# A change to a kernel

A Trainium2 kernel in raw Bass. Each change is traced through the code before it is run; then its result is given, and at the end why.

## The inputs

From the reference program:

~~~python
D_MODEL = 1024
BATCH = 1
SEQ = 512
DEPTH = 1
DEC_BATCH = 8
DEC_SEQ = 4
PAST_LEN = 4096
PAGE_SIZE = 128
HEAD_DIM = D_MODEL // 16
NSA_HEADS = 6
NSA_KV_HEADS = 2
NSA_GROUP = NSA_HEADS // NSA_KV_HEADS
NSA_WIDTH = NSA_HEADS * HEAD_DIM
NSA_KV_WIDTH = NSA_KV_HEADS * HEAD_DIM
CMP_BLOCK = 32
CMP_STRIDE = 16
CMP_HIDDEN = 2 * HEAD_DIM
SLC_BLOCK = 64
SLC_TOP = 8
NSA_WINDOW = 512
FORCE_SCORE = 1.0e4
DIL_PAIRS = ((128, 1), (512, 4), (2048, 16))
DIL_HEADS_PER_PAIR = 2
DIL_HEADS = DIL_HEADS_PER_PAIR * len(DIL_PAIRS)
DIL_WIDTH = DIL_HEADS * HEAD_DIM
POOL_WINDOWS = (2, 4, 8, 16)
POOL_WIDTH = D_MODEL // 4
POOL_GROUP_WIDTH = POOL_WIDTH // len(POOL_WINDOWS)
POOL_BUF = max(POOL_WINDOWS) - 1
MIX_WIDTH = NSA_WIDTH + DIL_WIDTH + POOL_WIDTH
IN_SPLITS = (NSA_WIDTH, 6 * NSA_KV_WIDTH, 3 * NSA_HEADS, 3 * DIL_WIDTH, POOL_WIDTH)
IN_COLS = sum(IN_SPLITS)
D_FF = 2816
Q_BLOCK = 128
NORM_EPS = 1e-6
SCALE = HEAD_DIM ** -0.5
~~~

The reference program's inputs, by name, type and shape:

~~~text
x_prompt: float32 [1, 512, 1024]
x_sample: float32 [8, 4, 1024]
cache_cmp_kv: float32 [1, 320, 128, 2, 2, 64]
cache_slc_kv: float32 [1, 320, 128, 2, 2, 64]
cache_win_kv: float32 [1, 8, 512, 2, 2, 64]
cache_dil0_kv: float32 [1, 8, 128, 2, 2, 64]
cache_dil1_kv: float32 [1, 8, 512, 2, 2, 64]
cache_dil2_kv: float32 [1, 8, 2048, 2, 2, 64]
state_pool: float32 [1, 8, 15, 256]
page_table: int32 [8, 32]
w_in: float32 [1, 1024, 2578]
w_out: float32 [1, 1024, 1024]
norm_gain: float32 [1, 3, 1024]
qk_gain: float32 [1, 6, 64]
ffn_in: float32 [1, 2, 1024, 5632]
ffn_out: float32 [1, 2, 2816, 1024]
cmp_w1: float32 [1, 2, 2048, 128]
cmp_b1: float32 [1, 2, 128]
cmp_w2: float32 [1, 2, 128, 64]
pool_w: float32 [1, 4, 64, 64]
pool_scale: float32 [1, 256]
~~~

## The kernel

This version passes the check below. Parts that the changes do not touch are left out, as marked.

~~~python
from contextlib import ExitStack
import numpy as np
import concourse.bass as bass
from concourse import mybir
F32 = mybir.dt.float32
F32R = mybir.dt.float32r
I32 = mybir.dt.int32
U32 = mybir.dt.uint32
ALU = mybir.AluOpType
ACT = mybir.ActivationFunctionType
AX = mybir.AxisListType
P = 128
D = 1024
KD = D // P
TP, NB, TS = 512, 8, 4
# ... lines 16 to 18 left out
QT_TILES = TP // P
PAGE, PAST = 128, 4096
NPG = PAST // PAGE
HD = 64
# ... lines 23 to 45 left out
IT_SLC, IT_WIN, IT_QB, IT_KB, IT_U, ITEMS = 3, 4, 5, 8, 11, 13
def const_layout():
    at, out = 0, {}
# ... lines 49 to 59 left out
CL, CN = const_layout()
def constants():
    c = np.zeros((P, CN), np.float32)
    def put(name, a):
        at, rows, n = CL[name]
        c[:rows, at:at + n] = a.reshape(rows, n)
# ... lines 66 to 75 left out
    seen = (np.arange(32)[None, None, :] * 16 + 31 <= pos) & (np.arange(32) < 31)[None, None, :]
# ... lines 77 to 92 left out
    last = np.zeros((P, 1))
# ... lines 94 to 107 left out
    for half in range(2):
        s[half * 16 + np.arange(P) // 8, half, np.arange(P)] = 1.0
    return s.reshape(NPG, 2 * P)
def build(nc, I, O):
    ctx = ExitStack()
    with ctx:
# ... lines 114 to 116 left out
        def sem(name):
            return ctx.enter_context(nc.semaphore(name))
# ... lines 119 to 123 left out
        place, at = {}, base
# ... lines 125 to 127 left out
        def put(name, shape, region, off=0, dt=F32):
            return nc.alloc_sbuf_tensor_at(name, shape, dt, offset=place[region] + 4 * off)
        XT = put("XT", [P, KD, T], "XT")
        HN = put("HN", [P, KD * T], "H")
        HNH = put("HNH", [P, KD, T], "H", dt=F32R)
        BIG = put("BIG", [P, 5 * COLS], "BIG")
        HIDH = put("HIDH", [P, BCH, T], "BIG", dt=F32R)
        HIDL = put("HIDL", [P, BCH, T], "BIG", BCH * T, dt=F32R)
        WR = put("WR", [P, 2 * RING * SLOT], "WR")
        WLO = put("WLO", [P, RING, SLOT], "WR", dt=F32R)
        WHI = put("WHI", [P, RING, SLOT], "WR", RING * SLOT, dt=F32R)
        QTR = put("QTR", [P, 11 * TP], "QTR")
        HNL = put("HNL", [P, KD, T], "QTR", dt=F32R)
        CKT = put("CKT", [P, NB, 256], "CKT")
        CV = put("CV", [P, NB, 2, P], "CV")
# ... lines 143 to 147 left out
        B1 = sb("B1", [P, 2])
        W2 = sb("W2", [P, 2, HD])
# ... lines 150 to 162 left out
        QD = sb("QD", [P, 3, NB, 8])
        QN = sb("QN", [P, 11, NS])
# ... lines 165 to 168 left out
        PS = ctx.enter_context(nc.psum_tensor("PS", [P, 8, 512], F32))
        HNk = HN[:, :].rearrange("p (k t) -> p k t", k=KD)
        MIXT = HNk
        MIXH, MIXL = HNL, HNH
        PROJ = BIG[:, :].rearrange("p (t c) -> p t c", t=5)
        QT = QTR[:, :].rearrange("p (m t) -> p m t", m=11)
        RAW = WR[:, 0:RING * SLOT].rearrange("p (s n) -> p s n", s=RING)
        HNF = QTR[:, 0:KD * T].rearrange("p (k t) -> p k t", k=KD)
        HIDF = BIG[:, BCH * T:2 * BCH * T].rearrange("p (n t) -> p n t", n=BCH)
        def const(name):
            at, rows, n = CL[name]
            return CO[0:rows, at:at + n]
        ident, ones = const("ident"), const("ones")
        eps = const("eps")
        RB = GB[:, 0, :, :]
        SQ, SQA = GB[:, 0, :, :], GB[:, 1, :, :]
        ld = {n: sem("ld_" + n) for n in ("const", "cw1", "small", "x", "page", "cw1b", "pieces")}
# ... lines 186 to 192 stand in the diff
        ck_ss, ck_sq, ck_n, ck_t = sem("ck_ss"), sem("ck_sq"), sem("ck_n"), sem("ck_t")
        landed = [sem(f"ring{s}_landed") for s in range(RING)]
        w_hi, w_lo, w_used = sem("w_hi"), sem("w_lo"), sem("w_used")
        rs = [{n: sem(f"rms{r}_{n}") for n in ("sq", "sum", "root", "f", "hi", "lo")} for r in range(3)]
# ... lines 197 to 202 stand in the diff
        po = {n: sem("po_" + n) for n in ("st", "stev", "dl", "mm", "ev")}
        pa = {n: sem("pa_" + n) for n in ("s", "sev", "nb", "exp", "p", "t", "tev", "pv", "oev",
                                          "cs", "cnb", "cexp", "cp")}
        sc = {n: sem("sc_" + n) for n in ("gx", "gm", "s", "mx", "mt", "dg", "bc", "sub", "exp", "sum", "den",
                                          "im", "imt", "pv", "rows", "turn", "ix")}
        sa = {n: sem("sa_" + n) for n in ("pack", "kt", "ktev", "ks", "add", "mx", "mt", "dg", "bc", "sub", "exp", "sum", "pv",
                                          "rev", "ot", "out", "ex")}
        ld_kv = [[sem(f"ld_kv{u}_pair{g}") for g in range(4)] for u in range(3)]
        ld_wd = [sem("ld_wd0"), sem("ld_wd1")]
        wo_ev = sem("wo_ev")
        mx = {n: sem("mix_" + n) for n in ("hi", "lo")}
        y_tr, y_ev, y_out = sem("y_tr"), sem("y_ev"), sem("y_out")
        cpy = sem("state_copies")
        block = ctx.enter_context(nc.Block())
# ... lines 217 to 231 stand in the diff
        QP = VV[:, :, :].rearrange("p a b -> p (a b)")[:, 0:5 * 384].rearrange("p (t g h d) -> p t g h d", t=5, g=3, h=2)
        SQT = GB[:, :, :, :].rearrange("p a b c -> p (a b c)")
        CW1B = WR[:, 0:4096].rearrange("p (v c e) -> p v c e", v=2, c=16)
        PCS = HN[0:32, 0:4096]
        o = 8192
        UT = WR[:, o:o + 1056].rearrange("p (c t) -> p c t", c=2)
        UTS = WR[:, o + 1056:o + 1360].rearrange("p (c b t) -> p c b t", c=2, b=NB)
        PTC = WR[:, o + 1360:o + 2384].rearrange("p (v s n) -> p v s n", v=2, s=8)
        HRW = WR[0:63, 4096 + 3208:4096 + 3464]
        HIDP = WR[:, o + 2384:o + 2512].rearrange("p (q n) -> p q n", q=4)
        PST = WR[0:120, o + 2512:o + 2768]
        CKTP = WR[:, o + 2768:o + 2800]
        CVPZ = WR[:, o + 2800:o + 2928]
        CVP = CVPZ[0:31, :]
        CKP = WR[0:31, o + 2928:o + 3056]
        T1 = BIG[:, 6400:7456].rearrange("p (c t) -> p c t", c=2)
        T2 = BIG[:, 7456:8512].rearrange("p (c t) -> p c t", c=2)
        T1S = BIG[:, 8512:8816].rearrange("p (c b t) -> p c b t", c=2, b=NB)
        T2S = BIG[:, 8816:9120].rearrange("p (c b t) -> p c b t", c=2, b=NB)
        DL = BIG[:, 9120:10144].rearrange("p (c t) -> p c t", c=2)
        DLS = BIG[:, 10144:10208].rearrange("p (c b t) -> p c b t", c=2, b=NB)
        PHD = BIG[:, 10208:10240].rearrange("p (c t) -> p c t", c=2)
        CKPS = BIG[0:31, 10240:10368]
        SB = BIG[:, 0:4608].rearrange("p (u b n) -> p u b n", u=3, b=3)
# ... lines 256 to 261 stand in the diff
        CMX, CDN, CWT = SM[:, 180:186], SM[:, 186:192], SM[:, 192:198]
        MX1 = SM[:, 198:201]
        def section_end(n):
            return -(-(SECTIONS[n][0] + SECTIONS[n][1] * HD) // CG)
        def tile_rows(tt):
            return P if tt < QT_TILES else NS
        def tok(tt):
            return slice(tt * P, tt * P + tile_rows(tt))
        units = []
        s_count = 0
        for i in range(QT_TILES):
            for hq in range(6):
# ... lines 274 to 286 left out
        KV = [WR[:, 0:8192], BIG[:, 0:8192], SAR[:, 24160:32352]]
        W0, W1 = BIG[:, 8192:11520], WR[:, 8192:11264]
        KWIN = [W0[:, 0:1024], W1[:, 0:1024]]
# ... lines 290 to 295 left out
        SCO = VVf[:, 0:336]
        EXS = [VVf[:, 336:672], VVf[:, 672:1008]]
# ... lines 298 to 307 left out
        IMT = CS[:, 1538:1666].rearrange("p (c r) -> p c r", c=2)
        IM = CS[0:64, 1666:1922]
        SCR, M8 = CS[0:64, 1922:1986], CS[0:64, 1986:1994]
        GX = CS[0:NS, 1994:2570].rearrange("p (c n) -> p c n", c=3)
# ... lines 312 to 321 left out
        def cached(b, x):
# ... lines 323 to 327 left out
            n, kk, at = ((4, KWIN, 120), (1, KDL0, 240), (4, KDL1, 248), (4, KDL2, 280))[x - 4]
            q = QA[:, b, :] if x == 4 else QD[:, x - 5, b, :]
            R = 24 if x == 4 else 8
            return [kk[w][:, j * 256:j * 256 + P] for j in range(n)], P, q, [ps[:, at + R * j:at + R * (j + 1)]
                                                                            for j in range(n)]
        def value_tiles(b):
            w, kv, ex = b % 2, KV[b % 3], EXS[b % 2]
# ... lines 335 to 341 left out
            at = lambda t, j: t[:, j * 256 + P:(j + 1) * 256]
# ... lines 343 to 349 left out
        def windows(V, link, u, a, b_, dl, n0, n, head):
            src, dst = u, a
            for step, w in enumerate((2, 4, 8, 16)):
                sh = w // 2
                c, q = step // 2, step % 2
                a_, s_ = dst[:, c:2], src[:, c:2]
                link(V.tensor_tensor(a_[..., w - 1:n], s_[..., w - 1:n], s_[..., w - 1 - sh:n - sh], ALU.add))
                r = slice(q * HD, (q + 1) * HD)
                pw = const("pool_w")[r, c:c + 1]
                if head:
                    hd = const("pool_head")[r, c * 16:(c + 1) * 16]
                    link(V.tensor_tensor(PHD[r, c, :], dst[r, c, n0:n0 + 16], hd, ALU.mult))
                    V.tensor_tensor(dl[r, c, 0:16], PHD[r, c, :], u[r, c, n0:n0 + 16], ALU.subtract)
                    m = n0 + 16
                else:
                    m = n0
                d = dl[r, c][..., m - n0:]
                if head:
                    link(V.tensor_tensor(d, dst[r, c][..., m:n], pw.to_broadcast([HD, n - m]), ALU.mult))
                    ins = V.tensor_tensor(d, d, u[r, c][..., m:n], ALU.subtract)
                else:
                    ins = V.scalar_tensor_tensor(d, dst[r, c][..., m:n], pw, u[r, c][..., m:n], ALU.mult, ALU.subtract)
                if step < 3:
                    link(ins)
                src, dst = dst, (b_ if dst is a else a)
            return ins
        @block.sync
        def _(sp):
# ... lines 378 to 423 left out
            for c in range(NCG):
                n = min(CG, COLS - c * CG)
                for x in range(2):
                    L = L_IN + 2 * c + x
# ... lines 428 to 483 left out
            for c in range(KD):
                L = L_OUT + c
# ... lines 486 to 490 left out
            for tt in range(5):
                R = tile_rows(tt)
                sp.wait_ge(y_ev, 2 * (tt + 1))
                dst = O["y_p"][0, tt * P:(tt + 1) * P, :] if tt < 4 else O["y_s"].rearrange("b t n -> (b t) n")
# ... lines 495 to 499 left out
        def _(pool):
# ... lines 501 to 514 left out
            for name, src, w in (("dil2_s", "cache_dil2_kv", 2048), ("dil1_s", "cache_dil1_kv", 512),
                                 ("win_s", "cache_win_kv", 512), ("dil0_s", "cache_dil0_kv", 128)):
                for b in range(NB):
                    pieces.append((O[name][0, b].rearrange("t x h d -> t (x h d)")[0:w - TS, :],
                                   I[src][0, b].rearrange("t x h d -> t (x h d)")[TS:w, :], copied))
                    copied += w - TS
            pieces.append((O["pool_s"][0][:, 0:15 - TS], I["state_pool"][0][:, TS:15], copied))
            assert len(pieces) == N_COPIES
            for dst, src, before in pieces:
                pool.wait_ge(w_used, 4 + 66 * before // copied)
                pool.dma_start(dst, src).then_inc(cpy, 16)
            n_link = [0]
            def link(ins):
                n_link[0] += 1
                ins.then_inc(p_ch, 1)
                pool.wait_ge(p_ch, n_link[0])
            pool.wait_ge(po["stev"], 1)
            pool.wait_ge(qt_act, ITEMS + 8)
# ... lines 533 to 538 stand in the diff
                        u = (2 * t + h) * 1024
                        row = b * 8 + h * TS + t
                        pool.indirect_dma_start(KV[b % 3][0:SEL7, u:u + 1024], None, slc_rows,
                                                bass.IndirectOffsetOnAxis(ap=IXS[:, row:row + 1], axis=0))\
                            .then_inc(ld_kv[b % 3][t], 16)
# ... lines 544 to 549 stand in the diff
            load_slc(2)
            for b in range(3, NB):
                pool.wait_ge(sa["pv"], b - 2)
                pool.wait_ge(ld_wd[(b - 1) % 2], 64 * ((b - 1) // 2 + 1))
# ... lines 554 to 559 stand in the diff
                mm = pe.matmul(PS[:, 7, s * NB:(s + 1) * NB], SELP[:, s, :], PTF[:, :], start=True, stop=True)
            mm.then_inc(ix, 1)
            pe.wait_ge(ld["x"], 48)
            for k in range(KD):
                if k >= 6:
                    pe.wait_ge(x_ev, k - 5)
                for tt in range(4):
                    pe.transpose(PS[:, k % 6, tt * P:(tt + 1) * P], XIN[:, tt, k * P:(k + 1) * P], ident)
                pe.transpose(PS[:, 6, k * NS:(k + 1) * NS], XIN[0:NS, 4, k * P:(k + 1) * P], ident[0:NS, 0:NS])\
                    .then_inc(x_tr, 1)
            def rms(r):
                if r == 0:
                    pe.wait_ge(ld["const"], 16)
                pe.wait_ge(rs[r]["sq"], 1)
                for hf in range(2):
                    mm = pe.matmul(PS[:, hf, 0:HALF], ones, SQA[:, hf, :], start=True, stop=True)
# ... lines 576 to 637 stand in the diff
                return pe.matmul(out, a[1], b[0], start=False, stop=last)
            def weights(sl, k, n, w):
                return tuple(t[:, sl, k * w + n[0]:k * w + n[1]] for t in (WHI, WLO))
            def halves(hf):
                return slice(hf * HALF, (hf + 1) * HALF)
            def ffn(f):
                pe.sem_inc(ff[f]["free"], 2)
                r = rs[2 * f]
                for blk in range(2):
                    L0 = L_FFN[f] + blk * L_BLOCK
                    e0 = blk * (BCH + KD)
                    def chunk(m, it, step):
                        L, e = L0 + 2 * m, e0 + m
                        pe.wait_ge(ff[f]["free"], it * step + (e + 1))
# ... lines 652 to 699 left out
            for c in range(NCG):
                L = L_IN + 2 * c
# ... lines 702 to 725 left out
            for m in range(ITEMS):
# ... lines 727 to 729 left out
                for tt in range(5):
                    R = tile_rows(tt)
                    src = QP[0:R, tt, m, :, :].rearrange("p h d -> p (h d)") if m < 3 else \
                        PROJ[0:R, tt, pcol[m]:pcol[m] + P]
                    dst = PS[:, 2 * (m % 4), tt * P:(tt + 1) * P] if tt < 4 else PS[:, 2 * (m % 4) + 1, 0:NS]
# ... lines 735 to 812 left out
            mm.then_inc(po["mm"], 1)
            pe.wait_ge(sc["rows"], 1)
            pe.transpose(PS[0:SEL7, 7, 0:64], ROWS.rearrange("p s r -> p (s r)"), ident[0:64, 0:64]).then_inc(sc["turn"], 1)
            pe.wait_ge(pc["n"], 1)
            pe.transpose(PS[:, 2, 0:31], CKP, ident[0:31, 0:31]).then_inc(pc["t"], 1)
            pe.wait_ge(sc["ix"], 1)
            pe.wait_ge(pc["ev2"], 1)
            pe.wait_ge(po["ev"], 4)
            pe.wait_ge(po["stev"], 1)
            def scores(u):
# ... lines 823 to 834 stand in the diff
                for x, b in enumerate(U["br"]):
# ... lines 836 to 845 stand in the diff
                if B >= 2:
                    pe.wait_ge(pa["tev"], B - 1)
                if U["nsa"] and x == 2:
                    pe.wait_ge(pa["cp"], U["i"] + 1)
                    pe.transpose(PS[:, 3 + B % 2, 0:P], SC[:, U["hq"], :], ident).then_inc(pa["t"], 1)
                    return
                pe.wait_ge(pa["p"], U["s0"] + x + 1)
                for y in range(U["i"] + 1 - U["br"][x]["j0"]):
                    mm = pe.transpose(PS[:, 3 + B % 2, y * P:(y + 1) * P], SB[:, u % 3, x, y * P:(y + 1) * P], ident)
                mm.then_inc(pa["t"], 1)
            def values(u, x):
                U = units[u]
                B = 3 * u + x
                if x == 0 and u >= 2:
                    pe.wait_ge(pa["oev"], u - 1)
                pe.wait_ge(pa["tev"], B + 1)
# ... lines 862 to 883 left out
            def keys(b, x):
# ... lines 885 to 896 left out
                if x:
                    tiles, rows, q, dst = cached(b, x - 1)
# ... lines 899 to 919 left out
            def spread(b):
# ... lines 921 to 952 left out
            for oc in range(KD):
                L = L_OUT + oc
# ... lines 955 to 958 left out
                for hf in range(2):
                    for k in range(KD):
                        if oc == 0 and hf == 0:
                            pe.wait_ge(mx["hi"], k + 1)
                            pe.wait_ge(mx["lo"], k + 1)
# ... lines 964 to 967 left out
            rms(2)
            pe.wait_ge(rs[2]["root"], 1)
            ffn(1)
            for tt in range(5):
                R = tile_rows(tt)
                for hf in range(2):
                    x = 2 * tt + hf
                    if x >= 4:
                        pe.wait_ge(y_ev, x - 3)
                    for k in range(4):
                        mm = pe.transpose(PS[0:R, x % 4, k * P:(k + 1) * P], XT[:, 4 * hf + k, tok(tt)], ident)
# ... lines 979 to 984 stand in the diff
            act.dma_start(PT8[:, :], I["page_table"]).then_inc(ld["small"], 16)
            act.dma_start(B1[:, :], I["cmp_b1"][0].rearrange("v e -> e v")).then_inc(ld["small"], 16)
            act.dma_start(W2[:, :, :], I["cmp_w2"][0].rearrange("v e d -> e v d")).then_inc(ld["small"], 16)
            for q in range(2):
                act.dma_start(PW[q * HD:(q + 1) * HD, :, :],
                              I["pool_w"][0].rearrange("(c q) i e -> q i c e", q=2)[q]).then_inc(ld["small"], 16)
            act.dma_start(PSC[:, :], I["pool_scale"][0].rearrange("(c p) -> p c", p=P)).then_inc(ld["small"], 16)
            act.wait_ge(ld["small"], SMALL)
            def lead(L, n, it=0, step=0, shift=0):
# ... lines 994 to 1035 stand in the diff
                    for k in range(KD):
                        act.wait_ge(rs[r]["f"], hf * KD + k + 1)
                        act.activation(HNH[:, k, t], HNF[:, k, t], ACT.Copy).then_inc(rs[r]["hi"], 1)
            def ffn(f, after):
                for blk in range(2):
                    L0 = L_FFN[f] + blk * L_BLOCK
                    e0 = blk * (BCH + KD)
                    def chunk(m, it, step, nxt):
                        e = e0 + m
                        lead(L0 + 2 * m + 2, nxt, it, 2 * step)
                        lead(L0 + 2 * m + 3, nxt, it, 2 * step)
                        act.wait_ge(w_used, it * (2 * step) + (L0 + 2 * m + 1))
                        act.wait_ge(ff[f]["free"], it * step + (e + 1))
                        act.activation(GB[:, e % 2, :, :], PS[:, 4 * (e % 2):4 * (e % 2) + 2, 0:HALF], ACT.Silu)\
                            .then_inc(ff[f]["silu"], 1)
                        act.wait_ge(ff[f]["mul"], it * step + (blk * BCH + m + 1))
# ... lines 1052 to 1075 left out
            for x in range(5 * NCG):
# ... lines 1077 to 1083 left out
                src = PS[0:P, x % 8, 0:n] if tt < 4 else PS[P - NS:P, x % 8, 0:n]
# ... lines 1085 to 1092 left out
            for m in range(ITEMS):
                act.wait_ge(qt_mm, m + 1)
                dst = QT[:, m, :] if m < IT_U else UT[:, m - IT_U, 16:528]
# ... lines 1096 to 1102 left out
            for kv in range(2):
                act.wait_ge(pc["tr"], kv + 1)
                for h in range(2):
                    for s in range(2):
                        src = PS[h * HD:(h + 1) * HD, kv, :].rearrange("p (s u n) -> p s u n", s=8, u=2)[:, :, s, :]
                        last = act.activation(PTC[s * HD:(s + 1) * HD, kv, :, h * 32:(h + 1) * 32], src, ACT.Copy)
# ... lines 1109 to 1125 left out
            def exps(u):
                U = units[u]
# ... lines 1128 to 1132 left out
                for x, b in enumerate(U["br"]):
                    n = (i + 1 - b["j0"]) * P
                    y = x if U["nsa"] else 0
                    last = act.activation(SB[:, u % 3, x, 0:n], SB[:, u % 3, x, 0:n], ACT.Exp,
                                          bias=NBI[:, u % 3, y:y + 1], scale=SCALE, accum_out=DEN[:, u % 3, x:x + 1])
                last.then_inc(pa["exp"], 1)
            def tevac(u):
                U = units[u]
                for x in range(3):
                    B = 3 * u + x
# ... lines 1143 to 1152 left out
            def pack(b, t):
# ... lines 1154 to 1158 left out
                for h in range(2):
                    src = KV[b % 3][0:SEL7, (2 * t + h) * 1024:(2 * t + h + 1) * 1024].rearrange("p (j c) -> p j c", j=4)
# ... lines 1161 to 1178 left out
            def rows_out(b):
                act.wait_ge(sa["pv"], b + 1)
                if b:
                    act.wait_ge(sa["ot"], b)
                act.activation(OSR, PS[0:6, 6, :], ACT.Copy).then_inc(sa["rev"], 1)
                act.activation(OWR, PS[0:24, 7, 0:P], ACT.Copy).then_inc(sa["rev"], 1)
                act.activation(ODR, PS[0:8, 7, P:4 * P], ACT.Copy).then_inc(sa["rev"], 1)
# ... lines 1186 to 1210 left out
            for x in range(1, 10, 2):
                R = tile_rows(x // 2)
                act.wait_ge(y_tr, x + 1)
                act.wait_ge(y_ev, x)
                act.activation(YO[0:R, x // 2, 512:1024], PS[0:R, x % 4, :], ACT.Copy).then_inc(y_ev, 1)
        @block.vector
        def _(dve):
            n_link = [0]
            def link(ins):
                n_link[0] += 1
# ... lines 1221 to 1226 stand in the diff
            V.tensor_scalar(IXC[:, :, :], PS[:, 7, 0:2 * NB].rearrange("p (s b) -> p s b", s=2), 8.0, RIP[:, 0:1],
                            ALU.mult, ALU.add).then_inc(ix, 1)
            for k in range(KD):
                dve.wait_ge(x_tr, k + 1)
                V.tensor_copy(XT[:, k, 0:TP], PS[:, k % 6, :]).then_inc(x_ev, 1)
            V.memset(HIDC[:, :, 255:256], 0.0)
            V.tensor_copy(XT[:, :, TP:T], PS[:, 6, 0:KD * NS].rearrange("p (k t) -> p k t", k=KD)).then_inc(x_ev, 1)
            def square(r, k):
                x = XT[:, k, :].rearrange("p (h t) -> p h t", h=2)
                if k == 0:
                    link(V.tensor_tensor(SQA, x, x, ALU.mult))
                    return
                link(V.tensor_tensor(SQ, x, x, ALU.mult))
                ins = V.tensor_tensor(SQA, SQA, SQ, ALU.add)
                if k < KD - 1:
                    link(ins)
                else:
                    ins.then_inc(rs[r]["sq"], 1)
# ... lines 1245 to 1247 left out
            dve.wait_ge(ld["small"], SMALL)
            def remain(L, n, it=0, step=0):
                sl = L % RING
# ... lines 1251 to 1293 stand in the diff
                dve.wait_ge(ck_sq, 1)
                link(V.reciprocal(SSC, SSC))
                link(V.tensor_tensor(ck3, ck3, SSC.unsqueeze(2).to_broadcast([P, 32, HD]), ALU.mult))
                V.tensor_tensor(ck3, ck3, QG[:, 1:2, :].to_broadcast([P, 32, HD]), ALU.mult).then_inc(ck_n, 1)
            def hn(r):
                if r:
                    dve.wait_ge(rs[r]["root"], 1)
                for hf in range(2):
                    t = slice(hf * HALF, (hf + 1) * HALF)
# ... lines 1303 to 1312 left out
            def ffn(f, after):
                for blk in range(2):
# ... lines 1315 to 1337 left out
                    for oc in range(KD):
# ... lines 1339 to 1343 left out
                        elif after:
                            remain(LO + oc + 2, after)
# ... lines 1346 to 1350 left out
                            ck_squares()
                        if (f, blk, oc) == (0, 0, 3):
                            ck_scale()
# ... lines 1354 to 1360 stand in the diff
            for n in range(4):
                last = V.tensor_copy(CKT[:, 2 * n:2 * n + 2, :], PS[:, 4 + n, :].rearrange("p (b c) -> p b c", b=2))
            hn(1)
            def squares_of(n):
# ... lines 1365 to 1368 left out
                for R, ts in ((P, (0, 2)), (P, (2, 4)), (NS, (4, 5))):
# ... lines 1370 to 1373 left out
                    ins = V.tensor_reduce(SS[0:R, ts[0]:ts[1], off:off + nh], q.rearrange("p (t n d) -> p t n d", t=nt, d=HD),
# ... lines 1375 to 1379 left out
            def scale_by(n):
                c, nh, g, off = SECTIONS[n]
                dve.wait_ge(hn_rt, n + 1)
                for R, ts, nt in ((P, slice(0, 4), 4), (NS, slice(4, 5), 1)):
# ... lines 1384 to 1388 left out
                    if n == 0:
                        for h in range(2):
                            ins = V.tensor_tensor(QP[0:R, ts, :, h, :], x[:, :, 3 * h:3 * h + 3, :],
                                                  gain.to_broadcast([R, nt, 3, HD]), ALU.mult)
                    else:
                        ins = V.tensor_tensor(x, x, gain.to_broadcast([R, nt, nh, HD]), ALU.mult)
# ... lines 1395 to 1406 left out
            for m in range(ITEMS):
                dve.wait_ge(qt_mm, m + 1)
                dst = QN[:, m, :] if m < IT_U else UTS[:, m - IT_U, :, 15:19]
                src = PS[:, 2 * (m % 4) + 1, 0:NS]
                if m >= IT_U:
                    src = src.rearrange("p (b t) -> p b t", b=NB)
# ... lines 1413 to 1416 left out
            for h in range(2):
                r = slice(h * HD, (h + 1) * HD)
                for g in range(3):
                    V.tensor_copy(QA[r, :, (h * 3 + g) * TS:(h * 3 + g + 1) * TS],
                                  QN[r, g, :].rearrange("p (b t) -> p b t", b=NB))
                    ins = V.tensor_copy(QD[r, g, :, h * TS:(h + 1) * TS],
# ... lines 1423 to 1427 left out
            for c in range(3):
                ins = V.tensor_tensor(GX[:, c, :].rearrange("p (b h t) -> p b h t", b=NB, h=6), own,
# ... lines 1430 to 1432 left out
            for c in range(2):
                last = V.tensor_copy(UTS[:, c, :, 0:15], PS[:, 4, c * P:c * P + 120].rearrange("p (b t) -> p b t", b=NB))
# ... lines 1435 to 1549 left out
                        ins = V.tensor_reduce(MX[:, u % 3, x:x + 1], SB[:, u % 3, x, 0:(i + 1 - b["j0"]) * P], AX.X,
                                              ALU.max)
# ... lines 1552 to 1563 left out
                    link(V.tensor_tensor(w[:, 0:2], w[:, 0:2], GT[:, i, U["hq"] * 3 + 1:U["hq"] * 3 + 3], ALU.mult))
# ... lines 1565 to 1579 left out
                    V.tensor_copy(MIXT[r, U["hq"] // 2, c], PS[rh, 5 + u % 2, 0:P]).then_inc(pa["oev"], 1)
# ... lines 1581 to 1706 left out
    arrays, ins, outs = {}, {}, {}
# ... lines 1708 to 1713 left out
        ins[name] = nc.dram_tensor(f"in_{name}", a.shape, mybir.dt.from_np(a.dtype), kind="ExternalInput").ap()
# ... lines 1715 to 1719 left out
~~~

## The check

Each version is built for the chip and then run in the instruction-level simulator with its race detector on. The run must end, and the outputs must be finite and agree with the reference within bounds. A version can fail by a data race, a semaphore race, a deadlock, NaN or inf, wrong values, a read of memory that it has not written, or a refusal by the build. The simulator fills memory that was never written with NaN and refuses most reads of bytes that still belong to an earlier tile.

## Change 1, to the kernel above

~~~diff
--- before.py
+++ after.py
@@ -186,7 +186,6 @@
         d_ch = sem("dve_chain")
         g_rows = [sem("g_rows0"), sem("g_rows1")]
         ix = sem("page_index_steps")
-        cw_parts = sem("cw1_parts")
         x_tr, x_ev = sem("x_tr"), sem("x_ev")
         t_done, ev_act, ev_dve = sem("t_done"), sem("ev_act"), sem("ev_dve")
         m_done, silu_done, w_done, w_copied = sem("m_done"), sem("silu_done"), sem("w_done"), sem("w_copied")
@@ -197,6 +196,7 @@
         ff = [{n: sem(f"ffn{f}_{n}") for n in ("silu", "free", "mul", "hi", "lo")} for f in range(2)]
         pj_mm, pj_ev = sem("pj_mm"), sem("pj_ev")
         hn_ss, hn_rt, qn, p_ch = sem("hn_ss"), sem("hn_rt"), sem("qn"), sem("pool_chain")
+        q_padded = sem("q_padded")
         qt_mm, qt_act, qt_dve = sem("qt_mm"), sem("qt_act"), sem("qt_dve")
         st_cmp, st_out = sem("st_cmp"), sem("st_out")
         pc = {n: sem("pc_" + n) for n in ("tr", "ev", "mm", "rows", "turn", "silu", "w", "ss", "rt", "n", "t", "ev2")}
@@ -217,15 +217,10 @@
         XIN = BIG[:, 0:5 * D].rearrange("p (t n) -> p t n", t=5)
         PB = [t[:, 0:8192].rearrange("p (h n) -> p h n", h=2) for t in (WR, BIG)]
         YO = BIG[:, 0:5 * D].rearrange("p (t n) -> p t n", t=5)
-        PCW = 258
-        CHUNK = 2 * 2 * 2 * PCW
-        PTX = [put(f"PT{n}", [P, 2, 2, 2, PCW], r, at + n % 2 * CHUNK, dt=F32R)
-               for n, (r, at) in enumerate((("BIG", 8192), ("BIG", 8192), ("H", 0), ("H", 0)))]
-        HIDC = BIG[:, 12320:12832].rearrange("p (u n) -> p u n", u=2)
-        CW1H = put("CW1H", [P, 2, 16, P], "QTR", dt=F32R)
-        CW1L = [put("CW1L0", [P, 16, P], "WR", 8192, dt=F32R), put("CW1L1", [P, 16, P], "CKT", dt=F32R)]
-        NCH = 8 * NB
-        CW1 = HN[:, 0:4096].rearrange("p (v c e) -> p v c e", v=2, c=16)
+        PTB = [BIG[:, 8192:12288].rearrange("p (h s n) -> p h s n", h=2, s=8),
+               HN[:, 0:4096].rearrange("p (h s n) -> p h s n", h=2, s=8)]
+        HIDC = BIG[:, 12288:12800].rearrange("p (u n) -> p u n", u=2)
+        CW1 = QTR[:, 0:4096].rearrange("p (v c e) -> p v c e", v=2, c=16)
         SELP = QTR[0:NPG, 4096:4096 + 2 * P].rearrange("p (s m) -> p s m", s=2)
         CK = VV[:, :, :].rearrange("p a b -> p (a b)")[:, 0:2048]
         CKS = CKT[:, :, :].rearrange("p b n -> p (b n)")
@@ -256,6 +251,7 @@
         PTS = BIG[:, 4608:6144].rearrange("p (u n) -> p u n", u=3)
         SC = BIG[:, 11776:12544].rearrange("p (h n) -> p h n", h=6)
         SS = SM[:, 0:110].rearrange("p (t n) -> p t n", t=5)
+        QZ = put("QZ", [P, 2, 12, P], "CKT")
         SSC = SM[:, 110:142]
         SSP = SM[0:31, 142:144]
         MX, DEN, WT, NBI = (SM[:, 144 + 9 * n:153 + 9 * n].rearrange("p (u n) -> p u n", u=3) for n in range(4))
@@ -533,6 +529,20 @@
             pool.wait_ge(qt_dve, ITEMS)
             pool.wait_ge(st_out, 16 * N_STATES)
             windows(nc.gpsimd, link, UT, T1, T2, DL, 16, 528, True).then_inc(po["dl"], 1)
+            def pad_queries(i):
+                if i >= 2:
+                    pool.wait_ge(pa["s"], 18 * (i - 1))
+                    pool.wait_ge(pa["cs"], 2 * (i - 1))
+                for m, item in ((0, 0), (3, IT_QB)):
+                    for h in range(2):
+                        r = slice(h * HD, (h + 1) * HD)
+                        ins = nc.gpsimd.tensor_copy(QZ[r, i % 2, 2 * m + h:2 * m + h + 5:2, :],
+                                                    QT[r, item:item + 3, i * P:(i + 1) * P])
+                ins.then_inc(q_padded, 1)
+            pool.wait_ge(sc["pv"], 1)
+            link(nc.gpsimd.memset(QZ[:, :, :, :], 0.0))
+            for i in range(2):
+                pad_queries(i)
             def load_slc(b):
                 for t in range(TS):
                     for h in range(2):
@@ -544,6 +554,8 @@
             pool.wait_ge(sc["ix"], 1)
             pool.wait_ge(pc["mm"], 1)
             load_slc(0)
+            for i in range(2, QT_TILES):
+                pad_queries(i)
             pool.wait_ge(pa["pv"], 3 * NU)
             pool.wait_ge(pa["oev"], NU)
             load_slc(1)
@@ -554,6 +566,7 @@
                 load_slc(b)
         @block.tensor
         def _(pe):
+            pe.sem_inc(m_done, 4)
             pe.wait_ge(ld["page"], 48)
             pe.wait_ge(ix, 1)
             for s in range(2):
@@ -576,62 +589,67 @@
                 mm.then_inc(rs[r]["sum"], 1)
             pe.wait_ge(x_ev, KD + 1)
             pe.wait_ge(ix, 3)
+            pe.wait_ge(ld["cw1"], 16)
             pe.wait_ge(ld["small"], SMALL)
-            def turn_pieces(X, p):
-                b, kv, q = X // 8, X // 4 % 2, X % 4
-                if X % 8 == 0 and p == 0:
-                    pe.wait_ge(g_rows[b % 2], 32 * (b // 2 + 1))
-                if X >= 2:
-                    pe.wait_ge(ev_dve, 2 * (X - 2) + p + 1)
-                for j in range(2):
-                    c = (4 * q + 2 * j + p) * 256 + kv * P
+            def tr_unit(b, par, kv, j, rows_ready):
+                if rows_ready is not None:
+                    pe.wait_ge(g_rows[par], rows_ready)
+                n = b * 16 + (8 * kv + j + 1)
+                pe.wait_ge(ev_act, n)
+                pe.wait_ge(ev_dve, n)
+                for s in range(2):
                     for half in range(2):
-                        mm = pe.transpose(PS[:, 2 * (X % 2) + p, j * 256 + half * P:j * 256 + (half + 1) * P],
-                                          PB[b % 2][:, half, c:c + P], ident)
+                        c = (2 * j + s) * 256 + kv * P
+                        mm = pe.transpose(PS[:, j % 4, s * 256 + half * P:s * 256 + (half + 1) * P],
+                                          PB[par][:, half, c:c + P], ident)
                 mm.then_inc(t_done, 1)
-            def hidden(X, after):
-                n, kv, q, pt = X // 4, X // 4 % 2, X % 4, PTX[X % 4]
-                pe.wait_ge(ev_dve, 2 * (X + 1))
-                if q == 0 and n >= 2:
-                    pe.wait_ge(silu_done, n - 1)
-                out = PS[:, 4 + n % 2, :].rearrange("p (h m) -> p h m", h=2)
-                for x in range(4):
-                    j, c = x // 2, x % 2
-                    w = 8 * c + 2 * q + j
-                    hi, lo = CW1H[:, kv, w, :], CW1L[kv][:, w, :]
-                    pe.matmul(out, hi, pt[:, 0, j, :, c:c + 256], start=(q == 0 and x == 0), stop=False)
-                    pe.matmul(out, hi, pt[:, 1, j, :, c:c + 256], start=False, stop=False)
-                    mm = pe.matmul(out, lo, pt[:, 0, j, :, c:c + 256], start=False, stop=(q == 3 and x == 3))
-                    if x == 3:
-                        mm.then_inc(m_done, 1)
-                    if x in after:
-                        after[x]()
-            def second(n):
-                kv = n % 2
-                pe.wait_ge(silu_done, n + 1)
-                if n >= 2:
-                    pe.wait_ge(w_copied, n - 1)
+            def hidden(b, kv, h, spread):
+                m = 2 * kv + h
+                pe.wait_ge(ev_act, b * 16 + (4 + 8 * kv + 8))
+                pe.wait_ge(ev_dve, b * 16 + (4 + 8 * kv + 8))
+                pe.wait_ge(silu_done, b * 4 + (m + 1))
+                for c in range(2):
+                    for s in range(8):
+                        mm = pe.matmul(PS[:, 4 + m % 2, 0:255], CW1[:, kv, 8 * c + s, :], PTB[kv][:, h, s, c:c + 255],
+                                       start=(c == 0 and s == 0), stop=(c == 1 and s == 7))
+                        if (c, s) in spread:
+                            spread[(c, s)]()
+                mm.then_inc(m_done, 1)
+            def second(b, m):
+                pe.wait_ge(silu_done, b * 4 + (2 + m + 1))
+                pe.wait_ge(w_copied, b * 4 + (m + 3))
                 for ct in range(2):
-                    for h in range(2):
-                        c = (ct * 2 + h) * HD
-                        mm = pe.matmul(PS[:, 6 + n % 2, c:c + HD], HIDC[:, h, ct * P:(ct + 1) * P], W2[:, kv, :],
-                                       start=True, stop=True)
+                    c = (ct * 4 + m) * HD
+                    mm = pe.matmul(PS[:, 6 + m % 2, c:c + HD], HIDC[:, m % 2, ct * P:(ct + 1) * P], W2[:, m // 2, :],
+                                   start=True, stop=True)
                 mm.then_inc(w_done, 1)
-            pe.wait_ge(cw_parts, 3)
-            for X in range(2):
-                for p in range(2):
-                    turn_pieces(X, p)
-            for X in range(NCH):
-                after = {}
-                if X + 2 < NCH:
-                    after = {2 * p + 1: (lambda X=X, p=p: turn_pieces(X + 2, p)) for p in range(2)}
-                elif X == NCH - 1:
-                    after = {0: lambda: rms(0)}
-                if X >= 4 and X % 4 == 0:
-                    after[2] = lambda X=X: second(X // 4 - 1)
-                hidden(X, after)
-            second(2 * NB - 1)
-            pe.wait_ge(w_copied, 2 * NB)
+            def compress(b, par, count, last):
+                T1u = lambda j: (lambda: tr_unit(b, par, 1, j, None))
+                at = [(0, 1), (0, 4), (0, 7), (1, 2)]
+                hidden(b, 0, 0, {at[n]: T1u(n) for n in range(4)})
+                hidden(b, 0, 1, {**{at[n]: T1u(4 + n) for n in range(4)}, (1, 5): lambda: second(b, 0)})
+                nxt = {} if last else {at[n]: (lambda n=n: tr_unit(b + 1, 1 - par, 0, n, count if n == 0 else None))
+                                       for n in range(4)}
+                hidden(b, 1, 0, {**nxt, (1, 5): lambda: second(b, 1)})
+                if last:
+                    pe.wait_ge(ev_act, 4 + 16 * NB)
+                    pe.wait_ge(ev_dve, 4 + 16 * NB)
+                    rms(0)
+                nxt = {} if last else {at[n]: (lambda n=n: tr_unit(b + 1, 1 - par, 0, 4 + n, None)) for n in range(3)}
+                hidden(b, 1, 1, {**nxt, (1, 5): lambda: second(b, 2)})
+                if not last:
+                    tr_unit(b + 1, 1 - par, 0, 7, None)
+                second(b, 3)
+            for j in range(8):
+                tr_unit(0, 0, 0, j, 32 if j == 0 else None)
+            with pe.Fori(0, NB // 2 - 1) as it:
+                compress(it * 2, 0, it * 32 + 32, False)
+                compress(it * 2 + 1, 1, it * 32 + 64, False)
+            compress(NB - 2, 0, 32 * (NB // 2), False)
+            compress(NB - 1, 1, 0, True)
+            pe.wait_ge(ev_act, 4 + 16 * NB)
+            pe.wait_ge(ev_dve, 4 + 16 * NB)
+            pe.wait_ge(w_copied, 4 + 4 * NB)
             def three(out, a, b, first, last):
                 pe.matmul(out, a[0], b[0], start=first, stop=False)
                 pe.matmul(out, a[0], b[1], start=False, stop=False)
@@ -823,12 +841,12 @@
                 U = units[u]
                 i = U["i"]
                 if U["new"]:
+                    pe.wait_ge(q_padded, i + 1)
                     if i:
                         pe.wait_ge(pa["cp"], i)
                     for hq in range(6):
-                        r = slice(hq // 3 * HD, hq // 3 * HD + HD)
-                        mm = pe.matmul(PS[:, 7, hq * 32:hq * 32 + 31], QT[r, hq % 3, i * P:(i + 1) * P],
-                                       CKTP[r, 0:31], start=True, stop=True)
+                        mm = pe.matmul(PS[:, 7, hq * 32:hq * 32 + 31], QZ[:, i % 2, 2 * (hq % 3) + hq // 3, :],
+                                       CKTP[:, 0:31], start=True, stop=True)
                         if hq % 3 == 2:
                             mm.then_inc(pa["cs"], 1)
                             pe.wait_ge(pa["cs"], 2 * i + hq // 3 + 1)
@@ -836,10 +854,10 @@
                     B = U["s0"] + x
                     if B >= 3:
                         pe.wait_ge(pa["sev"], B - 2)
-                    r = slice(b["h"] * HD, b["h"] * HD + HD)
                     n = (i + 1 - b["j0"]) * P
-                    pe.matmul(PS[:, B % 3, 0:n], QT[r, b["q"], i * P:(i + 1) * P],
-                              QT[r, b["k"], b["j0"] * P:(i + 1) * P], start=True, stop=True).then_inc(pa["s"], 1)
+                    m = 2 * (b["q"] if b["q"] < 3 else b["q"] - IT_QB + 3) + b["h"]
+                    pe.matmul(PS[:, B % 3, 0:n], QZ[:, i % 2, m, :],
+                              QT[:, b["k"], b["j0"] * P:(i + 1) * P], start=True, stop=True).then_inc(pa["s"], 1)
             def turn(u, x):
                 U = units[u]
                 B = 3 * u + x
@@ -979,6 +997,8 @@
                     mm.then_inc(y_tr, 1)
         @block.scalar
         def _(act):
+            act.sem_inc(ev_act, 4)
+            act.sem_inc(silu_done, 2)
             act.dma_start(NG[:, :, :], I["norm_gain"][0].rearrange("r (k p) -> p r k", p=P)).then_inc(ld["small"], 16)
             act.dma_start(QG[:, :, :].rearrange("p a d -> p (a d)"),
                           I["qk_gain"].rearrange("l a d -> l (a d)").to_broadcast([P, 6 * HD])).then_inc(ld["small"], 16)
@@ -994,42 +1014,52 @@
                 sl = L % RING
                 act.wait_ge(landed[sl], it * (4 * step) + 16 * (L // RING + 1))
                 act.activation(WHI[:, sl, 0:n], RAW[:, sl, 0:n], ACT.Copy).then_inc(w_hi, 1)
-            def evac_hi(X, p):
-                act.wait_ge(t_done, 2 * X + p + 1)
-                if X >= 4:
-                    act.wait_ge(m_done, X - 3)
-                for h in range(2):
-                    last = act.activation(PTX[X % 4][p * HD:(p + 1) * HD, 0, :, h, 0:256],
-                                          PS[h * HD:(h + 1) * HD, 2 * (X % 2) + p, :].rearrange("p (j n) -> p j n", j=2),
+            def evac(b, kv, j):
+                n = 8 * kv + j
+                act.wait_ge(t_done, b * 16 + (n + 1))
+                act.wait_ge(m_done, b * 4 + (2 * kv + 2))
+                for s in range(2):
+                    last = act.activation(PTB[kv][s * HD:(s + 1) * HD, 0, j, :], PS[0:HD, j % 4, s * 256:(s + 1) * 256],
                                           ACT.Copy)
                 last.then_inc(ev_act, 1)
-            def silu(n):
-                act.wait_ge(m_done, 4 * (n + 1))
-                if n:
-                    act.wait_ge(w_done, n)
-                act.activation(HIDC[:, :, 0:255], PS[:, 4 + n % 2, :].rearrange("p (h m) -> p h m", h=2)[:, :, 0:255], ACT.Silu,
-                               bias=B1[:, n % 2:n % 2 + 1]).then_inc(silu_done, 1)
+            def silu(b, m):
+                act.wait_ge(m_done, b * 4 + (4 + m + 1))
+                act.wait_ge(w_done, b * 4 + (m + 1))
+                act.activation(HIDC[:, m % 2, 0:255], PS[:, 4 + m % 2, 0:255], ACT.Silu, bias=B1[:, m // 2:m // 2 + 1])\
+                    .then_inc(silu_done, 1)
+            def compress(b, last):
+                for j in range(4):
+                    evac(b, 1, j)
+                silu(b, 0)
+                for j in range(4, 8):
+                    evac(b, 1, j)
+                if last:
+                    lead(0, KD * P)
+                    lead(1, KD * P)
+                silu(b, 1)
+                if not last:
+                    for j in range(4):
+                        evac(b + 1, 0, j)
+                silu(b, 2)
+                if last:
+                    rms(0)
+                if not last:
+                    for j in range(4, 7):
+                        evac(b + 1, 0, j)
+                silu(b, 3)
+                if not last:
+                    evac(b + 1, 0, 7)
             def rms(r):
                 if r == 0:
                     act.wait_ge(ld["const"], 16)
                 act.wait_ge(rs[r]["sum"], 1)
                 act.activation(RB, PS[:, 0:2, 0:HALF], ACT.Sqrt, bias=eps, scale=1.0 / D).then_inc(rs[r]["root"], 1)
-            act.wait_ge(ld["cw1"], 16)
-            for v in range(2):
-                act.activation(CW1H[:, v, :, :], CW1[:, v, :, :], ACT.Copy).then_inc(cw_parts, 1)
-            for X in range(2):
-                for p in range(2):
-                    evac_hi(X, p)
-            for X in range(NCH):
-                if X + 2 < NCH:
-                    for p in range(2):
-                        evac_hi(X + 2, p)
-                elif X == NCH - 1:
-                    lead(0, KD * P)
-                    lead(1, KD * P)
-                    rms(0)
-                if X % 4 == 3:
-                    silu(X // 4)
+            act.sem_inc(w_done, 2)
+            for j in range(8):
+                evac(0, 0, j)
+            with act.Fori(0, NB - 1) as it:
+                compress(it, False)
+            compress(NB - 1, True)
             def parts(r):
                 for hf in range(2):
                     t = slice(hf * HALF, (hf + 1) * HALF)
@@ -1221,6 +1251,8 @@
                 ins.then_inc(d_ch, 1)
                 dve.wait_ge(d_ch, n_link[0])
             V = nc.vector
+            dve.sem_inc(ev_dve, 4)
+            dve.sem_inc(w_copied, 4)
             dve.wait_ge(ld["page"], 48)
             V.tensor_copy(PTF[:, :], PTI[:, :]).then_inc(ix, 1)
             dve.wait_ge(ix, 2)
@@ -1251,43 +1283,52 @@
                 dve.wait_ge(w_hi, it * step + (L + 1))
                 V.tensor_tensor(WLO[:, sl, 0:n], RAW[:, sl, 0:n], WHI[:, sl, 0:n].bitcast(F32), ALU.subtract)\
                     .then_inc(w_lo, 1)
-            def evac_lo(X, p):
-                dve.wait_ge(ev_act, 2 * X + p + 1)
-                for h in range(2):
-                    pt = PTX[X % 4][p * HD:(p + 1) * HD, :, :, h, 0:256]
-                    src = PS[h * HD:(h + 1) * HD, 2 * (X % 2) + p, :].rearrange("p (j n) -> p j n", j=2)
-                    last = V.tensor_tensor(pt[:, 1], src, pt[:, 0].bitcast(F32), ALU.subtract)
+            def evac(b, kv, j):
+                n = 8 * kv + j
+                dve.wait_ge(t_done, b * 16 + (n + 1))
+                dve.wait_ge(m_done, b * 4 + (2 * kv + 2))
+                for s in range(2):
+                    last = V.tensor_copy(PTB[kv][s * HD:(s + 1) * HD, 1, j, :],
+                                         PS[HD:P, j % 4, s * 256:(s + 1) * 256])
                 last.then_inc(ev_dve, 1)
             CKb = CK.rearrange("p (b c n) -> p b c n", b=NB, c=2)
-            def rows_out(n):
-                dve.wait_ge(w_done, n + 1)
-                dst = CV[:, n // 2, :, :] if n % 2 else CKb[:, n // 2, :, :]
-                V.tensor_copy(dst, PS[:, 6 + n % 2, 0:256].rearrange("p (c n) -> p c n", c=2)).then_inc(w_copied, 1)
-            dve.wait_ge(cw_parts, 2)
-            V.tensor_tensor(CW1L[0][:, :, :], CW1[:, 0, :, :], CW1H[:, 0, :, :].bitcast(F32), ALU.subtract)
-            V.tensor_tensor(CW1L[1][:, :, :], CW1[:, 1, :, :], CW1H[:, 1, :, :].bitcast(F32), ALU.subtract).then_inc(cw_parts, 1)
-            dve.wait_ge(cw_parts, 3)
-            for pt in PTX:
-                V.memset(pt[:, :, :, :, 256:PCW].bitcast(F32), 0.0)
-            for X in range(2):
-                for p in range(2):
-                    evac_lo(X, p)
-            for X in range(NCH):
-                if X + 2 < NCH:
-                    for p in range(2):
-                        evac_lo(X + 2, p)
-                if X % 2 and X >= NCH - 16:
-                    square(0, (X + 16 - NCH) // 2)
-                if X == NCH - 1:
+            def rows_out(b, m):
+                dve.wait_ge(w_done, b * 4 + (2 + m + 1))
+                src = PS[:, 6 + m % 2, :].rearrange("p (c q d) -> p c q d", c=2, q=4)[:, :, m, :]
+                dst = CKb if m < 2 else CV[:, :, :, :]
+                h = m % 2
+                bb = bass.ds(b, 1) if not isinstance(b, int) else slice(b, b + 1)
+                V.tensor_copy(dst[:, bb, :, h * HD:(h + 1) * HD].rearrange("p a c d -> p (a c) d"), src)\
+                    .then_inc(w_copied, 1)
+            def compress(b, last):
+                for j in range(8):
+                    evac(b, 1, j)
+                    if last:
+                        square(0, j)
+                rows_out(b, 0)
+                if not last:
+                    for j in range(4):
+                        evac(b + 1, 0, j)
+                rows_out(b, 1)
+                if not last:
+                    for j in range(4, 7):
+                        evac(b + 1, 0, j)
+                else:
                     remain(0, KD * P)
                     remain(1, KD * P)
                     inverse()
-                if X >= 4 and X % 4 == 0:
-                    rows_out(X // 4 - 1)
-            rows_out(2 * NB - 1)
+                rows_out(b, 2)
+                if not last:
+                    evac(b + 1, 0, 7)
+                rows_out(b, 3)
+            for j in range(8):
+                evac(0, 0, j)
+            with dve.Fori(0, NB - 1) as it:
+                compress(it, False)
+            compress(NB - 1, True)
             ck3 = CK.rearrange("p (n d) -> p n d", d=HD)
             def ck_squares():
-                dve.wait_ge(w_copied, 2 * NB)
+                dve.wait_ge(w_copied, 4 + 4 * NB)
                 link(V.tensor_tensor(CKS, CK, CK, ALU.mult))
                 V.tensor_reduce(SSC, CKS.rearrange("p (n d) -> p n d", d=HD), AX.X, ALU.add).then_inc(ck_ss, 1)
             def ck_scale():
@@ -1354,7 +1395,7 @@
                         if f == 0 and blk == 1:
                             dve.wait_ge(ff[f]["free"], 2 + eo + oc + 1)
                             square(1, oc)
-            dve.wait_ge(m_done, NCH)
+            dve.wait_ge(m_done, 4 + 4 * NB)
             hn(0)
             ffn(0, KH * CG)
             dve.wait_ge(ck_t, 1)
~~~

### Trace

1. Hunks in order.
- Semaphore `cw_parts` removed; `q_padded` added.
- Views: `PTX`, `CW1H`, `CW1L`, `NCH` go. New are `PTB[0]` = `BIG[:, 8192:12288]`, `PTB[1]` = `HN[:, 0:4096]`, `HIDC` = `BIG[:, 12288:12800]` and `CW1` = `QTR[:, 0:4096]`.
- `QZ` [P, 2, 12, P] is placed at region "CKT".
- Pool: `memset(QZ)` and `pad_queries(0..3)`, with waits on `sc["pv"]`, `pa["s"]`, `pa["cs"]`.
- PE: `m_done` seeded with 4. `tr_unit` uses banks 0-3, `hidden` banks 4/5, `second` banks 6/7, inside `Fori`. Score matmuls read `QZ` over 128 partitions.
- ACT: seeds `ev_act` 4, `silu_done` 2, `w_done` 2; `evac` reads `PS[0:HD, j % 4]`; `silu`.
- DVE: seeds `ev_dve` 4, `w_copied` 4; `evac` reads `PS[HD:P, j % 4]`; `rows_out`; final counts `4 + 4 * NB`.

2. Transpose banks. Unit N = 16b + 8kv + j writes bank N % 4 and waits `ev_act`, `ev_dve` ≥ N+1. With the seed of 4 this means N−3 evacuations, so unit N−4 has left that bank. N=0 waits for 1, N=4 for 5, N=127 for 128 of a final 132. Each `evac` waits `t_done` ≥ N+1. The ring holds.

3. Do the ACT and DVE `evac` collide in one bank? ACT reads partitions 0:64 and DVE reads 64:128, which are quadrants 0-1 against 2-3. The Trainium skill, "PSUM — Partial Sum Buffer", states that different quadrants of one bank may be accessed at once, while the same bank and quadrant collide even for two reads. The writes go to `h=0` and `h=1` of `PTB`, which are disjoint.

4. `PTB` reuse. `evac(b, kv, j)` waits `m_done` ≥ 4b + 2kv + 2. For kv=0 that is 4b−2 hidden groups, so (b−1, m=1), the last reader of `PTB[0]`, is done. For kv=1 it is 4b groups, so (b−1, m=3) is done. `hidden` waits for 4 + 16b + 8kv + 8 evacuations on both engines, which covers all eight j. All 256 columns are written, and `c:c + 255` reaches column 255 at most.

5. Banks 4/5 and `HIDC`. With g = 4b+m, `hidden` waits `silu_done` ≥ g+1, which is silu g−2 after the seed of 2. `silu` waits `m_done` ≥ g+5 (hidden g) and `w_done` ≥ g+1 (second g−2, the last reader of `HIDC[:, m % 2]`). Column 255 comes from `V.memset(HIDC[:, :, 255:256], 0.0)`, which follows the view. It precedes the `x_ev` increment that PE awaits with `KD + 1`.

6. Banks 6/7. `second` g waits `w_copied` ≥ g+3, that is g−1 copies, so `rows_out` g−2 has left the bank. It writes columns (ct·4+m)·64, at most 448:512. `rows_out` reads the same columns through `q=4` after `w_done` ≥ g+3. The final values are `w_copied` = `m_done` = 36 = `4 + 4 * NB`.

7. Cycle? In `hidden(b,0,0)` PE waits on evacuations of (b,0,4..7), already issued. ACT `evac(b,1,0)` needs `m_done` ≥ 4b+4, met by the end of b−1. `second(b,0)` needs `silu(b,0)`, which sits behind evacuations (b,1,0..3), whose transposes came earlier. `second(b,3)` needs `silu(b,3)` and DVE `rows_out(b,1)`, and both precede `evac(b+1,0,7)` in their queues. For the last b, PE's `rms(0)` needs `square(0,7)`, issued inside the DVE evacuation loop. DVE `inverse()` follows `rows_out(7,1)`, and ACT `rms(0)` follows `silu(7,2)`, which needs only hidden 2 and `second(7,0)`. No cycle appears.

8. `g_rows`. For it=0, b+1=1 waits `g_rows[1]` ≥ 32 and b+1=2 waits `g_rows[0]` ≥ 64. For it=2, b+1=6 waits for 128, and b=7 waits for `32 * 4` = 128. These equal the old `32 * (b // 2 + 1)`. `t_done` still counts 16 per batch, ending at 16(b+1). The loader's wait lines are left out.

9. Seeds. `w_done` is incremented once by ACT before `evac(0,0,0)`. The first PE increment follows `silu(0,0)`, which is later in ACT's queue, so DVE's wait ≥ 3 is always met by `second` 0. The other seeded semaphores have one incrementing engine each.

10. `CW1` now lies at `QTR[0:4096]`, beside `SELP` at 4096. PE gains `wait_ge(ld["cw1"], 16)`. `HNF` overwrites it only after `dve.wait_ge(m_done, 4 + 4 * NB)`. The load itself is left out.

11. Removed waits. With `cw_parts` goes the ACT wait on `ld["cw1"]` and the DVE waits for 2 and 3. Their buffers are gone too. `PTB[0]` at 8192 is clear of `XIN` (0:5120) and `PB[1]` (0:8192).

12. `QZ` size. It holds 2·12·128 = 3072 floats, 12288 bytes per partition. `CKT` is 8·256 = 2048 floats, 8192 bytes. `QZ` therefore runs 4096 bytes past `CKT`, into the following region. `CV` (8192 bytes) is declared next, but the region table is left out.

13. Are those bytes dead when the memset runs? The guard is `pool.wait_ge(sc["pv"], 1)`. The group `sc` lists "s", "exp", "pv", "rows", "turn", "ix", and PE passes `sc["rows"]` and `sc["ix"]` before `scores`. This points to `sc["pv"]` following the decode reads of `CKT` and `CV`. Those matmuls are left out, so the printed lines neither confirm nor break the guard.

14. `pad_queries` indices. With m=0 and h=0, `0:5:2` gives 0, 2, 4. With m=3 and h=1, `7:12:2` gives 7, 9, 11. PE reads 2q + h, or 2(q−5+3) + h, which are the same slots. The other half of the partitions stays zero from the linked memset, so a 128-row contraction adds zeros. The four copies write disjoint slots or partitions. The queries are ordered by `qt_act` ≥ `ITEMS + 8`.

15. Do the wider reads meet unwritten data? `QT[:, b["k"], ...]` is written on all partitions by `dst = QT[:, m, :]`. `CKTP[:, 0:31]` was already read on both halves, for hq 0-2 and hq 3-5.

16. `QZ` slot reuse. `pad_queries(2)` waits `pa["s"]` ≥ 18 and `pa["cs"]` ≥ 2; `pad_queries(3)` waits for 36 and 4. `pa["cs"]` gains 2 per tile, which matches. For `pa["s"]`, six NSA heads with two score branches (x == 2 uses `SC`) give 12. Six dilated heads give 6 more, for 18. The unit table is left out, so this count rests on the printed hints only. PE waits `q_padded` ≥ i+1 at `U["new"]`. Pool reaches tiles 2 and 3 after `sc["ix"]` and `pc["mm"]`, which come before PE's `scores`, and before its wait on `pa["pv"]`.

17. Bank 7 at `scores`. The compressed matmuls now span all rows instead of two row tiles, with `start=True` on disjoint columns and no accumulation.

18. Weighing. Every printed count agrees by hand, and no printed line shows a certain fault. The riskiest new access is the `QZ` memset over `CKT` and 4096 bytes beyond it, guarded by `pool.wait_ge(sc["pv"], 1)`. Next come the constant 18 and the same-bank evacuations of step 3. If one of these fails, a data race is the likeliest form. The forecast is a pass.

Verdict before the run: it passes the check (chance of passing: 62 in 100).

### Result

The version failed with a data race.

~~~text
RaceCondition: Serialization hazard (Pool instruction with Q7 core 0 writing SBUF partitions 64-79 then Pool instruction with Q7 core 4 writing SBUF partitions 64-79): the earlier instruction is Pool instruction #74 and engine Pool is only synchronized with Pool instructions through #73 when the current instruction issues; two Q7 cores both reading, or both writing, the same 16 SBUF partitions at the same time can corrupt data and hang the Pool engine (seen on trn2 hardware). Make the Pool engine wait for the earlier instruction's completion before it issues the current one.
Earlier instruction:
I-649 :  PL TensorTensor wait:S[pool_chain]>=15 out=[dt.float32@BIG_52_set+834608:[[12890, 64], [1, 496]]] in=[dt.float32@BIG_52_set+834608:[[12890, 64], [1, 496]], dt.float32@WR_55_set+729648:[[11264, 64], [1, 496]]] op=AluOpType.subtract  update:S[po_dl]++1
Current instruction:
I-651 :  PL Memset wait:S[sc_pv]>=1 out=[dt.float32@QZ_66_set:[[3072, 128], [1, 3072]]] mode=Const constant=0  update:S[pool_chain]++1
~~~

## Trying a fix

The message sets Pool instruction #74, the last subtract of `windows` (I-649, 64 partitions, increment of `po_dl`), against the new `memset(QZ)` (I-651, 128 partitions, wait `sc_pv` >= 1). Q7 cores are counted from the operand's start partition. For step 3, `r` starts at `q * HD` = 64, so core 0 writes partitions 64-79; the memset starts at 0, so core 4 writes them. `windows` links its final `ins` only for `step < 3`, and `pool_chain` >= 15 covers only #73. The change's memset set it off. Pool needs a completion wait in between. `po["dl"]` may have another incrementer in left-out lines, so a wait on it could be ambiguous; linking the subtract and then signalling is exact. `pad_queries` keeps one core assignment per half, and its memset is linked.

~~~diff
--- before.py
+++ after.py
@@ -529,5 +529,6 @@
             pool.wait_ge(qt_dve, ITEMS)
             pool.wait_ge(st_out, 16 * N_STATES)
-            windows(nc.gpsimd, link, UT, T1, T2, DL, 16, 528, True).then_inc(po["dl"], 1)
+            link(windows(nc.gpsimd, link, UT, T1, T2, DL, 16, 528, True))
+            pool.sem_inc(po["dl"], 1)
             def pad_queries(i):
                 if i >= 2:
~~~

`link` makes Pool wait for the last subtract through `p_ch`, which only Pool increments in the printed lines. `po["dl"]` still rises by one, after that wait, so readers of `DL` keep their order and the memset follows a finished instruction. The remaining risks are the `QZ` bytes past `CKT`, the meaning of `sc["pv"]` in left-out lines, the count 18, and the detector carrying the order through `sem_inc`. A pass is likelier than not. Chance of passing: 77 in 100.

The patched version failed with a data race.

~~~text
RaceCondition: Serialization hazard (Pool instruction with Q7 core 0 reading SBUF partitions 64-79 then Pool instruction with Q7 core 4 reading SBUF partitions 64-79): the earlier instruction is Pool instruction #83 and engine Pool is only synchronized with Pool instructions through #75 when the current instruction issues; two Q7 cores both reading, or both writing, the same 16 SBUF partitions at the same time can corrupt data and hang the Pool engine (seen on trn2 hardware). Make the Pool engine wait for the earlier instruction's completion before it issues the current one.
Earlier instruction:
I-662 :  PL TensorCopy out=[dt.float32@QZ_66_set+199040:[[3072, 64], [256, 3], [1, 128]]] in=[dt.float32@QTR_58_set+363136:[[5632, 64], [512, 3], [1, 128]]]  update:S[q_padded]++1
Current instruction:
[cut]
~~~

### A second try, on top of the first

The first fault is gone: the `memset` is past, and a hazard that it hid now shows. I-662 is the last copy of `pad_queries(1)`: #75 is the linked memset and #76-#83 are eight copies. It starts at partition 64, so core 0 reads 64-79. The current instruction is cut, but its core 4 on 64-79 means a start at partition 0 and more than 64 partitions. The next Pool work that fits is likely `load_slc(0)`, whose indirect DMA reads `IXS[:, row:row + 1]`. Nothing makes Pool wait on `q_padded`. The same slip stands in reverse where `load_slc(0)` precedes `pad_queries(2)`. Waiting for `q_padded` alone leaves that. Padding all four tiles first, then waiting for `q_padded` >= `QT_TILES`, closes both; no padding follows a `load_slc`.

~~~diff
--- before.py
+++ after.py
@@ -543,5 +543,5 @@
             pool.wait_ge(sc["pv"], 1)
             link(nc.gpsimd.memset(QZ[:, :, :, :], 0.0))
-            for i in range(2):
+            for i in range(QT_TILES):
                 pad_queries(i)
             def load_slc(b):
@@ -555,7 +555,6 @@
             pool.wait_ge(sc["ix"], 1)
             pool.wait_ge(pc["mm"], 1)
+            pool.wait_ge(q_padded, QT_TILES)
             load_slc(0)
-            for i in range(2, QT_TILES):
-                pad_queries(i)
             pool.wait_ge(pa["pv"], 3 * NU)
             pool.wait_ge(pa["oev"], NU)
~~~

`q_padded` rises once per tile, only on Pool, so 4 covers every copy before `load_slc(0)`; the half-partition copies keep the same cores among themselves. The new risk is a deadlock: `pad_queries(3)` needs `pa["s"]` >= 36, so no engine may need `load_slc(0)` before tile 1's scores. The units use all PSUM banks, which makes that unlikely. `QZ` beyond `CKT` and the count 18 remain unproved. Chance of passing: 72 in 100.

The patched version passed the check.

The run confirms that the patched version passes; it was not run on a chip. The patch cures both reported pairs by making Pool wait for completion. It gives up the early `load_slc(0)`: that load now also waits for `pa["s"]` >= 36 and `pa["cs"]` >= 4. The two hunks of the second try were not run apart, so no run proved that padding tiles 2 and 3 had to move ahead of the load. That the load is the second reader rests on its place in the queue and on the value of `SEL7`, which is left out. The printed lines show no other place to mend.

## Why change 1 failed

The messages give the deciding rule: two Q7 cores must not both read, or both write, the same 16 partitions at once, even at disjoint bytes. The cores are counted from the operand's start partition, so a change of start between two Pool instructions changes the core that serves a partition. The second fault falls under the same rule, with two reads in place of two writes.

Before the change, the last subtract of `windows` was followed in the printed lines by no Pool compute instruction. The next Pool work was `load_slc(0)`, behind the waits on `sc["ix"]` and `pc["mm"]`, and that version passed; how those waits order the subtract is left out. The change put a memset and eight copies between them.

The Trainium skill, "GPSIMD Engine Reference", warns that consecutive Pool instructions are no barrier between cores. The message reports that on trn2 such an overlap can corrupt data and hang the engine. Whether two cores meet depends on timing.

The trace in hindsight. Step 13 checked the memset only against other engines: "The guard is `pool.wait_ge(sc["pv"], 1)`". It never looked at the memset's predecessor on Pool. The printed `if step < 3: link(ins)` and `windows(...).then_inc(po["dl"], 1)` show that the last subtract lacks a completion wait of its own. The lines that raise `sc["pv"]` are left out, but the first message shows that waiting for it does not cover that subtract.

Step 14's "The four copies write disjoint slots or partitions" is true, but it asked only about bytes. The second message names the last copy of tile 1. The copies needed no link among themselves in the patched version; what was missing was a Pool wait between them and the next Pool instruction that reads the same partitions through other cores. Step 16 placed the padding of tiles 2 and 3 in Pool's queue and checked only the waits across engines. It never named `load_slc(0)`, which follows the copies of tile 1 in that queue.

Step 18 named the right instruction and the right kind of failure as a fallback, but for the wrong reason, and its forecast of a pass was wrong. The 4096-byte overrun of step 12 (12288 − 8192), the constant 18 and the same-bank evacuations of step 3 all remain in the patched version, which passes. The counts of steps 2, 4, 5, 6 and 8 recount correctly.

To carry over. When a change adds a GPSIMD compute instruction, check it against every instruction before and after it in the Pool queue that no Pool completion wait or drain separates from it, an indirect DMA included. Where their start partitions put different cores on the same 16 partitions, both reading or both writing, a Pool wait that covers the earlier one's completion, or an explicit Pool drain, has to stand between them, even with disjoint bytes. Copies on partitions 0-63 and 64-127 share no partition and need no such wait. A helper's last instruction that only signals another engine is the place to look.
